# A change to a kernel

A Trainium2 kernel in Tile. Each change is traced through the code before it is run; then its result is given, and at the end why.

## The inputs

From the reference program:

~~~python
D_MODEL = 1024
BATCH = 1
SEQ = 1024
DEPTH = 1
CHUNK = 64
Q_BLOCK = 128
NORM_EPS = 1e-6
MLA_HEADS = 8
MLA_Q_RANK = 384
MLA_KV_RANK = 256
MLA_NOPE = 64
MLA_ROPE = 32
MLA_QK_DIM = MLA_NOPE + MLA_ROPE
MLA_V = 64
ROPE_THETA = 10000.0
FOX_HEADS = 8
FOX_HEAD_DIM = 64
FOX_WIDTH = FOX_HEADS * FOX_HEAD_DIM
SSM_HEADS = 16
SSM_HEAD_DIM = 64
SSM_INNER = SSM_HEADS * SSM_HEAD_DIM
SSM_GROUPS = 2
SSM_STATE = 128
SSM_CONV = 4
SSM_XBC = SSM_INNER + 2 * SSM_GROUPS * SSM_STATE
D_FF = 2816
FFN_CONV = 3
N_BRANCH = 3
MLA_OUT = MLA_HEADS * MLA_V
MLA_IN = MLA_Q_RANK + MLA_KV_RANK + MLA_ROPE
FOX_IN = 3 * FOX_WIDTH + FOX_HEADS
SSM_IN = SSM_INNER + SSM_XBC + SSM_HEADS
GATE_IN = N_BRANCH * D_MODEL
D_IN = MLA_IN + FOX_IN + SSM_IN + GATE_IN
kernel_name = "hybrid_mla_fox_ssd_gated_block"
~~~

The reference program's inputs, by name, type and shape:

~~~text
x: float32 [1, 1024, 1024]
positions: int32 [1, 1024]
norm_mix_g: float32 [1, 1024]
w_in: float32 [1, 1024, 7864]
b_gate: float32 [1, 3072]
mla_q_norm_g: float32 [1, 384]
mla_w_uq: float32 [1, 384, 768]
mla_kv_norm_g: float32 [1, 256]
mla_w_ukv: float32 [1, 256, 1024]
mla_q_gain: float32 [1, 96]
mla_k_gain: float32 [1, 96]
fox_q_gain: float32 [1, 64]
fox_k_gain: float32 [1, 64]
fox_b_f: float32 [1, 8]
ssm_conv_w: float32 [1, 4, 1536]
ssm_conv_b: float32 [1, 1536]
ssm_dt_bias: float32 [1, 16]
ssm_A_log: float32 [1, 16]
ssm_D: float32 [1, 16]
ssm_norm_g: float32 [1, 1024]
w_br_mla: float32 [1, 512, 1024]
w_br_fox: float32 [1, 512, 1024]
w_br_ssm: float32 [1, 1024, 1024]
w_out: float32 [1, 1024, 1024]
norm_ffn_g: float32 [1, 1024]
ffn_w_up: float32 [1, 1024, 5632]
ffn_conv_w: float32 [1, 3, 5632]
ffn_conv_b: float32 [1, 5632]
ffn_w_down: float32 [1, 2816, 1024]
~~~

## The kernel

This version passes the check below. Parts that the changes do not touch are left out, as marked.

~~~python
import math
from contextlib import ExitStack
import numpy as np
import concourse.bass as bass
import concourse.tile as tile
from concourse import mybir
from concourse.masks import make_identity
from concourse._compat import with_exitstack
F32 = mybir.dt.float32
F32R = mybir.dt.float32r
BF16 = mybir.dt.bfloat16
I32 = mybir.dt.int32
# ... lines 13 to 15 left out
PSUM = bass.MemoryType.PSUM
DRAM = bass.MemoryType.DRAM
P = 128
D = 1024
S = 1024
NT = S // P
# ... lines 22 to 33 left out
def block_kernel(ctx: ExitStack, tc: tile.TileContext, x, positions, norm_mix_g, w_in, b_gate,
# ... lines 35 to 39 left out
    V, A, G, T, SY = nc.vector, nc.scalar, nc.gpsimd, nc.tensor, nc.sync
# ... lines 41 to 50 left out
    keep = ("ident", "pc_f1", "pc_f2", "pc_n")
# ... lines 52 to 72 left out
    ident = const([P, P], F32, "ident")
    make_identity(nc, ident)
    cp2.tile([P, 8], F32, name="lead2", tag="lead2")
    identb = const([P, P], BF16, "identb")
    G.tensor_copy(identb, ident)
# ... lines 78 to 80 left out
    G.affine_select(out=tri, in_=ones, compare_op=ALU.is_ge, fill=0.0, base=0,
                    pattern=[[1, P]], channel_multiplier=-1)
    strict = const([P, P], F32, "strict")
    G.affine_select(out=strict, in_=ones, compare_op=ALU.is_gt, fill=0.0, base=0,
                    pattern=[[-1, P]], channel_multiplier=1)
    mssd = const([P, 4, P], BF16, "mssd")
    G.memset(mssd, 0.0)
    G.affine_select(out=mssd, in_=mssd, compare_op=ALU.is_ge, fill=NEG, base=0,
                    pattern=[[0, 4], [1, P]], channel_multiplier=-1)
    mfox = const([P, P], BF16, "mfox")
    G.memset(mfox, 0.0)
    G.affine_select(out=mfox, in_=mfox, compare_op=ALU.is_ge, fill=NEG, base=0,
                    pattern=[[-1, P]], channel_multiplier=1)
# ... lines 94 to 109 left out
    def uid(s):
        cnt[0] += 1
        return f"{s}_{cnt[0]}"
    def split(h, l, src, he=None, le=None):
        he = he or A
        le = le or V
        i = A.activation(h, src, AF.Copy) if he is A else he.tensor_copy(h, src)
        return i, le.tensor_sub(l, src, f32(h))
    def rsqrt(pool, y, v, n):
        yi = pool.tile([P, n], I32, name=uid("rs_i"), tag="rs_i")
        V.tensor_single_scalar(yi, v.bitcast(I32), 1, op=ALU.logical_shift_right)
# ... lines 121 to 142 left out
    def norm_tile(pool, tag, spool, psp, xt, gbc, h, l, t, ptag):
# ... lines 144 to 149 left out
        A.activation(xn, xt, AF.Square, accum_out=ss)
# ... lines 151 to 154 left out
        if wide:
            A.activation(xn, xg, AF.Copy, scale=r)
# ... lines 157 to 159 left out
        for g in range(2):
            pt = psp.tile([P, 4, P], F32, name=uid("pt"), tag=ptag, bufs=2)
            for j in range(4):
                k = 4 * g + j
                T.transpose(pt[:, j, :], xn[:, k * P:(k + 1) * P], ident)
            hs = h[half][:, 4 * g:4 * g + 4, c0:c0 + P]
            ls = l[half][:, 4 * g:4 * g + 4, c0:c0 + P]
            A.activation(hs, pt, AF.Copy)
# ... lines 168 to 175 left out
    psp = pjp.enter_context(TP("psb", 1, space=PSUM))
    def acc(name="acc", tag="mm"):
        return psp.tile([P, 512], F32, name=uid(name), tag=tag, bufs=4 if tag == "mm" else 2)
    def tps(shape=None):
        return psp.tile(shape or [P, 4, P], F32, name=uid("tp"), tag="tp", bufs=2)
    def rope_and_columns(rp):
# ... lines 182 to 202 left out
        G.tensor_mul(ang, pos_f.unsqueeze(2).to_broadcast([P, NT, 16]),
                     invt.unsqueeze(1).to_broadcast([P, NT, 16]))
# ... lines 205 to 234 left out
        V.scalar_tensor_tensor(out=ra, in0=rc, scalar=-1.0, in1=rc, op0=ALU.mult, op1=ALU.max)
# ... lines 236 to 238 left out
        A.activation(cos, ra, AF.Sin, bias=hpi, scale=-1.0)
# ... lines 240 to 243 left out
        pt = psp.tile([P, 84], F32, name="pcp", tag="tp", bufs=2)
        T.transpose(pt, pr, ident[0:84, 0:84])
        A.activation(pc_g, pt, AF.Copy, scale=0.5)
        for dst, srcs in ((pc_f1, (ffn_conv_w[:, 0, :], ffn_conv_w[:, 1, :])),
# ... lines 248 to 251 left out
            pt = psp.tile([P, 88], F32, name=uid("pcp"), tag="tp", bufs=2)
            T.transpose(pt, pr, ident[0:88, 0:88])
            A.activation(dst, pt, AF.Copy)
        pr = rp.tile([NK, P], F32, name="pr_n", tag="prn", bufs=1)
        SY.dma_start(pr, ssm_norm_g.rearrange("o (r p) -> (o r) p", p=P))
        pt = psp.tile([P, NK], F32, name="pcn", tag="tp", bufs=2)
        T.transpose(pt, pr, ident[0:NK, 0:NK])
        A.activation(pc_n, pt, AF.Copy)
# ... lines 260 to 277 left out
    with ExitStack() as p0:
# ... lines 279 to 283 left out
        def wsplit(pool, tag, shape, pieces):
            h = pool.tile(shape, F32R, name=tag + "h", tag=tag + "h", bufs=1)
            l = pool.tile(shape, F32R, name=tag + "l", tag=tag + "l", bufs=1)
            for k, c0, c1, srcs in pieces:
# ... lines 288 to 290 left out
                split(h[:, k, c0:c1], l[:, k, c0:c1], raw[:, 0:c1 - c0])
            return h, l
        def load_x(t):
            xt = ap_.tile([P, D], F32, name=uid("xt"), tag="xt", bufs=3)
            SY.dma_start(xt, x[0, t * P:(t + 1) * P, :])
            xts.append(xt)
        load_x(0)
        gmix = bcast(norm_mix_g[0], D, "gmix", ap_)
        norm_tile(ap_, "xn", mp, psp, xts[0], gmix, hnh, hnl, 0, "tp")
# ... lines 300 to 309 left out
        norm_tile(ap_, "xn", mp, psp, xts[1], gmix, hnh, hnl, 1, "tp")
        for t in range(NT):
            if t + 3 < NT:
                load_x(t + 3)
            if t + 2 < NT:
                norm_tile(ap_, "xn", mp, psp, xts[t + 2], gmix, hnh, hnl, t + 2, "tp")
# ... lines 316 to 327 left out
            A.activation(krs[:, t, :], p2[:, 256:288], AF.Copy)
            A.activation(small[:, t, :], p2[:, 288:312], AF.Copy)
# ... lines 330 to 339 left out
            for k0, k1 in ((0, 3), (3, 5)):
                pt = tps()
                for k in range(k0, k1):
                    T.transpose(pt[:, k - k0, :], cn[:, k * P:(k + 1) * P], ident)
                A.activation(ch[t][:, k0:k1, :], pt[:, 0:k1 - k0, :], AF.Copy)
# ... lines 345 to 353 left out
    def load_cols(pool, tag, c0, n, bufs):
        h = pool.tile([P, NK, n], F32R, name=uid(tag), tag=tag + "h", bufs=bufs)
        l = pool.tile([P, NK, n], F32R, name=uid(tag), tag=tag + "l", bufs=bufs)
        for k in range(0, NK, 2):
            raw = pool.tile([P, 2, n], F32, name=uid("raw"), tag=tag + "r", bufs=2)
            SY.dma_start(raw, w_inv[:, k:k + 2, c0:c0 + n])
            split(h[:, k:k + 2, :], l[:, k:k + 2, :], raw)
        return h, l
    with ExitStack() as pm:
# ... lines 363 to 368 left out
        def rope(eng, dst, src, t, n):
            c = cos[:, t:t + 1, :].to_broadcast([P, n, 16])
            s = sin[:, t:t + 1, :].to_broadcast([P, n, 16])
# ... lines 372 to 383 left out
        for t in range(NT):
# ... lines 385 to 387 left out
            for i in range(2):
# ... lines 389 to 392 left out
                A.activation(qn[:, 4 * i:4 * i + 4, :], p[:, :384].rearrange("p (h d) -> p h d", d=96), AF.Copy)
            for i in range(2):
# ... lines 395 to 400 left out
                A.activation(kv[:, hs, :], pv_[:, :, 0:64], AF.Copy)
                split(vv[:, hs, 0:64], vv[:, hs, 64:128], pv_[:, :, 64:128])
# ... lines 403 to 416 left out
            V.tensor_mul(qn, qn, rq[:, 0:8].unsqueeze(2).to_broadcast([P, 8, 96]))
            V.tensor_mul(kn[:, :, 0:64], kv, rq[:, 8:16].unsqueeze(2).to_broadcast([P, 8, 64]))
            qr = mp.tile([P, 8, 32], F32, name=uid("qr"), tag="qr", bufs=1)
            G.tensor_mul(qr, qn[:, :, 64:96], grq.unsqueeze(1).to_broadcast([P, 8, 32]))
            rope(G, qn[:, :, 64:96], qr, t, 8)
            krg = mp.tile([P, 1, 32], F32, name=uid("krg"), tag="krg", bufs=1)
            G.tensor_mul(krg, krs[:, t:t + 1, :], grk.unsqueeze(1))
            krr = mp.tile([P, 1, 32], F32, name=uid("krr"), tag="krr", bufs=1)
            rope(G, krr, krg, t, 1)
            G.tensor_mul(kn[:, :, 64:96], krr.to_broadcast([P, 8, 32]),
                         rq[:, 8:16].unsqueeze(2).to_broadcast([P, 8, 32]))
            for src, col, dsts in ((qn, gq_col, (q_h, q_l)), (kn, gk_col, (k_h, k_l))):
                for g in range(2):
                    pt = tps()
                    for j in range(4):
                        T.transpose(pt[:96, j, :], src[:, 4 * g + j, :], ident)
                    sh = mp.tile([96, 4, P], F32R, name=uid("sh"), tag="sh")
                    sl = mp.tile([96, 4, P], F32R, name=uid("sl"), tag="sl")
                    A.activation(sh, pt[:96, :, :], AF.Copy, scale=col)
                    V.scalar_tensor_tensor(out=sl, in0=pt[:96, :, :], scalar=col, in1=f32(sh),
                                           op0=ALU.mult, op1=ALU.subtract)
                    for dst, st in zip(dsts, (sh, sl)):
                        SY.dma_start(dst[4 * g:4 * g + 4, :, t * P:(t + 1) * P].rearrange("h d s -> d h s"), f32(st))
        for c0 in (0, 256):
            if c0:
                vcols.append(load_cols(fvp, "v", C_FQ + 1024 + c0, 256, 1))
            vh, vl = vcols[-1]
            for t in range(NT):
# ... lines 445 to 447 left out
                split(vt[:, :, 0:64], vt[:, :, 64:128], p.rearrange("p (h d) -> p h d", d=64))
# ... lines 449 to 454 left out
    dend = const([P, NT, 16], F32, "dend")
# ... lines 456 to 461 left out
    def ft(n, shape=(P, NT, 24), d=F32):
        return fp.tile(list(shape), d, name=n, tag=n)
    yv, yn, e, rec, s_, s2, q_, mn = (ft(n) for n in ("yv", "yn", "e", "rec", "s_", "s2", "q_", "mn"))
    V.tensor_add(yv, small, b24.unsqueeze(1).to_broadcast([P, NT, 24]))
    V.scalar_tensor_tensor(out=yn, in0=yv, scalar=-1.0, in1=yv, op0=ALU.mult, op1=ALU.min)
# ... lines 467 to 473 left out
        V.scalar_tensor_tensor(out=q_, in0=q_, scalar=1.0 / c, in1=s2, op0=ALU.add, op1=ALU.mult)
    V.scalar_tensor_tensor(out=q_, in0=q_, scalar=1.0, in1=s_, op0=ALU.add, op1=ALU.mult)
    V.tensor_scalar_max(mn[:, :, 8:24], yv[:, :, 8:24], 0.0)
    V.scalar_tensor_tensor(out=dt, in0=q_[:, :, 8:24], scalar=2.0, in1=mn[:, :, 8:24],
                           op0=ALU.mult, op1=ALU.add)
    lf = ft("lf", (P, NT, 8))
    V.tensor_scalar_min(mn[:, :, 0:8], yv[:, :, 0:8], 0.0)
    V.scalar_tensor_tensor(out=lf, in0=q_[:, :, 0:8], scalar=-2.0, in1=mn[:, :, 0:8],
                           op0=ALU.mult, op1=ALU.add)
    def gate_sums():
# ... lines 484 to 495 left out
        for g in range(2):
            pt = tps([8, 4, P])
            for j in range(4):
                T.transpose(pt[:, j, :], F[:, 4 * g + j, :], ident)
            split(Fh[:, 512 * g:512 * g + 512], Fl[:, 512 * g:512 * g + 512], pt.rearrange("p j s -> p (j s)"))
        neg = fp.tile([8, P], F32, name="neg", tag="neg")
        V.memset(neg, -1.0)
        for r in range(4):
            for dst, c in ((fq_l, neg), (fk_h, ones[0:8, :])):
                if (dst is fq_l) == (r < 2):
                    SY.dma_start(dst[:, 64 + r, :], f32((Fh, Fl)[r % 2]))
                else:
                    SY.dma_start(dst[:, 64 + r, :].rearrange("h (a s) -> h a s", s=P),
                                 c.unsqueeze(1).to_broadcast([8, NT, P]))
# ... lines 510 to 512 left out
        V.scalar_tensor_tensor(out=dtA, in0=dt, scalar=-1.0,
                               in1=Ab.unsqueeze(1).to_broadcast([P, NT, 16]), op0=ALU.mult, op1=ALU.mult)
# ... lines 515 to 519 left out
        for i, dst in enumerate((ea, dend, cdec)):
            A.activation(dst.rearrange("p t h -> p (t h)"), pd[:, 128 * i:128 * i + 128], AF.Exp)
        V.tensor_mul(dend, dend, dt)
# ... lines 523 to 528 left out
        pt = tps([P, P])
        T.transpose(pt, cum, ident)
        ct = fp.tile([P, 2, P], F32R, name="ct", tag="ct")
        split(ct[:, 0, :], ct[:, 1, :], pt)
        SY.dma_start(cum_d.rearrange("a r s -> r a s"), f32(ct))
    with ExitStack() as px:
        xp = px.enter_context(TP("xp", 2))
        def load512(c0):
            h = xp.tile([P, NK, 512], F32R, name=uid("w5h"), tag=f"w5h{units // NT % 2}", bufs=1)
            l = xp.tile([P, NK, 512], F32R, name=uid("w5l"), tag=f"w5l{units // NT % 2}", bufs=1)
            for k in range(0, NK, 2):
                raw = fpl.tile([P, 2, 512], F32, name=uid("raw"), tag="wr")
                SY.dma_start(raw, w_inv[:, k:k + 2, c0:c0 + 512])
                split(h[:, k:k + 2, :], l[:, k:k + 2, :], raw)
# ... lines 543 to 555 left out
        for which in (3, 0, 1, 4):
# ... lines 557 to 560 left out
            for t in range(NT):
# ... lines 562 to 573 left out
                else:
# ... lines 575 to 583 left out
                    V.tensor_mul(qn, p.rearrange("p (h d) -> p h d", d=64),
                                 r.unsqueeze(2).to_broadcast([P, 8, 64]))
                    pt = tps()
                    for j in range(4):
                        T.transpose(pt[:, j, :], qn[:, 2 * j:2 * j + 2, :].rearrange("p h d -> p (h d)"), ident)
                    col = (fq_col, fk_col)[which]
                    sh = xp.tile([P, 4, P], F32R, name=uid("fsh"), tag="fsh", bufs=1)
                    sl = xp.tile([P, 4, P], F32R, name=uid("fsl"), tag="fsl", bufs=1)
                    A.activation(sh, pt, AF.Copy, scale=col)
                    V.scalar_tensor_tensor(out=sl, in0=pt, scalar=col, in1=f32(sh),
                                           op0=ALU.mult, op1=ALU.subtract)
                    for dst, st in zip(((fq_h, fq_l), (fk_h, fk_l))[which], (sh, sl)):
                        dv_ = dst.rearrange("(a b) d s -> b d a s", b=2)
                        for b in range(2):
                            SY.dma_start(dv_[b, 0:64, :, t * P:(t + 1) * P], f32(st[64 * b:64 * b + 64, :, :]))
    pf.close()
    pjp.close()
    def load_w(pool, src, nk=NK, he=None, le=None):
        raw = pool.tile([P, nk, P], F32, name=uid("wr"), tag="wr")
        SY.dma_start(raw, src)
        h = pool.tile([P, nk, P], F32R, name=uid("wh"), tag="wh")
        l = pool.tile([P, nk, P], F32R, name=uid("wl"), tag="wl")
        split(h, l, raw, he, le)
        return h, l
    psg = ctx.enter_context(ExitStack())
    psf = psg.enter_context(TP("psfill", 2, space=PSUM))
    clk = [0.0]
    queue = []
    def later(us, fn):
        h = [clk[0] + us, uid(""), fn]
        queue.append(h)
        return h
    def run_until(us):
        while queue:
            h = min(queue, key=lambda e: e[0])
            if h[0] > us:
                return
            queue.remove(h)
            h[2]()
    def force(h):
        if h is not None and any(e is h for e in queue):
            run_until(h[0])
    class Ring:
        def __init__(self, pool, shape, dt, tag, bufs):
            self.a = (pool, shape, dt, tag, bufs)
            self.last = []
        def get(self):
            pool, shape, dt, tag, bufs = self.a
            if len(self.last) >= bufs:
                force(self.last[-bufs][0])
            self.last.append([None])
            return pool.tile(shape, dt, name=uid(tag), tag=tag, bufs=bufs), self.last[-1]
    f_t4 = Ring(fpl, [P, S], F32, "t4", 4)
    f_wr, f_wh, f_wl = (Ring(fpl, [P, NK, P], d, n, 2) for n, d in (("wr", F32), ("wh", F32R), ("wl", F32R)))
    f_ps = Ring(psf, [P, 512], F32, "mm", 2)
    def fill_load(c0):
        raw, rl = f_wr.get()
        SY.dma_start(raw, w_inv[:, :, c0:c0 + P])
        h, _ = f_wh.get()
        l, _ = f_wl.get()
        later(4.0, lambda: A.activation(h, raw, AF.Copy))
        rl[0] = later(5.3, lambda: V.tensor_sub(l, raw, f32(h)))
        return h, l, rl
    def conv_done(j, u, ul, t0):
        a, al = f_t4.get()
        t = [t0]
        def step(us, fn):
            h = later(t[0], fn)
            t[0] += us
            return h
        def tap(d, c0, c1):
            w = pc_g[:, 24 + 12 * (3 - d) + j:25 + 12 * (3 - d) + j]
            return lambda: V.scalar_tensor_tensor(out=a[:, c0:c1], in0=u[:, c0 - d:c1 - d], scalar=w,
                                                  in1=a[:, c0:c1], op0=ALU.mult, op1=ALU.add)
        def out(c0, c1):
            return lambda: V.scalar_tensor_tensor(out=u[:, c0:c1], in0=u[:, c0:c1], scalar=1.0, in1=a[:, c0:c1],
                                                  op0=ALU.add, op1=ALU.mult)
        step(1.4, lambda: G.tensor_scalar(a, u, pc_g[:, 60 + j:61 + j], pc_g[:, 72 + j:73 + j],
                                          op0=ALU.mult, op1=ALU.add))
        for d in (1, 2, 3):
            for c0, c1 in ((512, S), (d, 512)):
                step(2.0, tap(d, c0, c1))
        for c0, c1 in ((0, 512), (512, S)):
            step(1.6, lambda c0=c0, c1=c1: A.activation(u[:, c0:c1], a[:, c0:c1], AF.Tanh))
        step(1.1, out(0, 512))
        al[0] = step(1.0, out(512, S))
        ul[0] = step(0.0, lambda: SY.dma_start(xbc_d[j], u))
    def all_fill():
        conv = [("c", j, C_XBC + j * P) for j in range(12)]
        gates = [(b, j, C_G + b * D + j * P) for b in (1, 0, 2) for j in range(NK)]
        blocks = [e for n in range(12) for e in (conv[n], gates[n])] + gates[12:]
        nxt = fill_load(blocks[0][2])
        for n, (kind, j, c0) in enumerate(blocks):
            wh, wl, rl = nxt
            if n + 1 < len(blocks):
                nxt = fill_load(blocks[n + 1][2])
            force(rl[0])
            u, ul = f_t4.get()
            for half in range(2):
                ps, pl = f_ps.get()
                hs = slice(512 * half, 512 * half + 512)
                for k in range(NK):
                    for i, (a, b) in enumerate(((wh, hnh), (wh, hnl), (wl, hnh))):
                        T.matmul(ps, a[:, k, :], b[half][:, k, :], start=(k == 0 and i == 0),
                                 stop=(k == NK - 1 and i == 2))
                    if k % 2 == 1 and k < NK - 1:
                        yield 1.3
                if kind == "c":
                    fn = lambda ps=ps, hs=hs, u=u: A.activation(u[:, hs], ps, AF.Copy)
                else:
                    fn = lambda ps=ps, hs=hs, u=u, r=8 * kind + j: A.activation(
                        u[:, hs], ps, AF.Tanh, bias=pc_g[:, r:r + 1], scale=0.5)
                pl[0] = later(1.4, fn)
                if half == 1:
                    if kind == "c":
                        conv_done(j, u, ul, 2.2)
                    else:
                        ul[0] = later(2.0, lambda u=u, g=g_d[kind][j]: SY.dma_start(g, u))
                yield 1.3
    fill = all_fill()
    owed = [0.0]
    def advance(gen):
        c = next(gen, None)
        if c is not None:
            clk[0] += c
            run_until(clk[0])
        return c
    def merge(streams, fill_us):
        st = [[e[0], max(e[1], 0.01), 0.0, e[2] if len(e) > 2 else 0.0] for e in streams]
        owed[0] += fill_us
        if owed[0] > 0.65:
            st.append([fill, owed[0], 0.0, 0.0])
        while st:
            s_ = min(st, key=lambda e: e[3] + (1.0 - e[3]) * e[2] / e[1])
            if s_[0] is fill and s_[2] >= s_[1] - 0.65:
                owed[0] -= s_[2]
                st.remove(s_)
                continue
            c = advance(s_[0])
            if c is None:
                st.remove(s_)
            else:
                s_[2] += c
    class Head:
        pass
    def load_head(pool, br, h):
        o = Head()
        o.br, o.h = br, h
        t = [pool.tile([P, S], F32R, name=uid(n), tag=n) for n in ("qk0", "qk1", "qk2", "qk3")]
        if br == 0:
            parts = ((0, 0, k_h), (1, 0, k_l), (2, 0, q_h), (3, 0, q_l))
            kh, kl, qh, ql = (e[0:96] for e in t)
            o.passes = ((qh, kh), (qh, kl), (ql, kh))
        else:
            parts = ((0, 0, fk_h), (1, 0, fk_h[:, 0:64, :]), (1, 64, fk_l), (2, 0, fq_h), (2, 64, fq_h), (3, 0, fq_l))
            o.passes = ((t[2], t[1]), (t[3][0:68], t[0][0:68]))
        for i, r, src in parts:
            n = src.shape[1]
            SY.dma_start(f32(t[i][r:r + n, :]), src[h])
        return o
    def load_values(pool, o):
        o.vv = pool.tile([P, NT, P], F32R, name=uid("vv"), tag="vv")
        SY.dma_start(f32(o.vv), (v_d, fv_d)[o.br].rearrange("(t p) h c -> p t h c", p=P)[:, :, o.h, :])
    def row_chunks(i):
        n = i + 1
        if n <= 4:
            return [(0, n * P)]
        c = (n + 1) // 2 if n < 8 else 4
        return [(0, c * P), (c * P, n * P)]
    def score_row(o, i, pn):
        mask = (mmla, mfox)[o.br]
        n = i + 1
        chunks = row_chunks(i)
        p_, _ = a_pm.get()
# ... lines 758 to 761 left out
        for ci, (a, b) in enumerate(chunks):
# ... lines 763 to 768 left out
            if last:
                T.matmul(ps[:, b - a - P:b - a], identb, mask, start=False, stop=True)
            c = len(o.passes) * w / 2400
            later(c + 0.1, lambda ps=ps, ci=ci, a=a, b=b: V.reduce_max(
                nmx[:, ci:ci + 1], ps[:, :b - a], axis=AX, negate=True))
            pss.append((ps, pl))
            if not last:
                yield c
        two = len(chunks) == 2
        if two:
            later(c + 0.8, lambda: V.tensor_tensor(nmx[:, 2:3], nmx[:, 0:1], nmx[:, 1:2], op=ALU.min))
        nb = nmx[:, 2:3] if two else nmx[:, 0:1]
        for ci, (a, b) in enumerate(chunks):
            pss[ci][1][0] = later(c + 0.9 + 0.1 * ci, lambda ci=ci, a=a, b=b: A.activation(
                p_[:, a:b], pss[ci][0][:, :b - a], AF.Exp, bias=nb, accum_out=rs[:, ci:ci + 1]))
        def norm():
            if two:
                V.tensor_add(rs[:, 2:3], rs[:, 0:1], rs[:, 1:2])
            V.reciprocal(rs[:, 3:4], rs[:, 2:3] if two else rs[:, 0:1])
            G.tensor_scalar(p_[:, 0:n * P], p_[:, 0:n * P], rs[:, 3:4], 0.0, op0=ALU.mult, op1=ALU.add)
        rl[0] = later(c + 2.6, norm)
        pn.append((p_, rl))
        yield c + 0.05
    def scores(o, jp, pn):
        for i in (2 * jp, 2 * jp + 1):
            yield from score_row(o, i, pn)
    def values(o, jp, pn):
        po = o_acc[:, jp % 2, :]
        def pv(kp, th, tl):
            full = kp < jp
            k0, k1 = 2 * kp, 2 * kp + 1
            T.matmul(po, o.vv[:, k0, :], th[:, 0:256], start=kp == 0, stop=False)
            if full:
                T.matmul(po, o.vv[:, k1, :], th[:, 256:512], start=False, stop=False)
                T.matmul(po, o.vv[:, k1, :], tl[:, 256:512], start=False, stop=False)
            else:
                T.matmul(po[0:64, 128:256], o.vv[:, k1, 0:64], th[:, 256:384], start=False, stop=False)
                T.matmul(po[0:64, 128:256], o.vv[:, k1, 64:128], th[:, 256:384], start=False, stop=False)
                T.matmul(po[0:64, 128:256], o.vv[:, k1, 0:64], tl[:, 256:384], start=False, stop=False)
            T.matmul(po, o.vv[:, k0, :], tl[:, 0:256], start=False, stop=not full)
        def done():
            o1, l1 = a_o1.get()
            o2, l2 = a_o2.get()
            later(0.5, lambda: A.activation(o1, po[64:128, :], AF.Copy))
            def fin():
                V.tensor_add(o2, po[0:64, :], o1)
                SY.dma_start(att_d[o.br][o.h * 64:o.h * 64 + 64, jp * 256:jp * 256 + 256], o2)
            l1[0] = l2[0] = o_last[jp % 2] = later(0.9, fin)
        for _, rl in pn:
            force(rl[0])
        for kp in range(jp + 1):
            pt, pl = a_tp.get()
            off = 0
            for k in (2 * kp, 2 * kp + 1):
                for qi in ((0, 1) if k <= 2 * jp else (1,)):
                    T.transpose(pt[:, off:off + P], pn[qi][0][:, k * P:k * P + P], ident)
                    off += P
            th, _ = a_th.get()
            tl, _ = a_tl.get()
            c = 0.11 * off / P
            later(c + 0.05, lambda th=th, pt=pt, off=off: A.activation(th[:, :off], pt[:, :off], AF.Copy))
            pl[0] = later(c + 0.6, lambda th=th, tl=tl, pt=pt, off=off: V.tensor_sub(
                tl[:, :off], pt[:, :off], f32(th[:, :off])))
            pend.append((pv, kp, th, tl, pl, jp, done if kp == jp else None))
            yield c
            if len(pend) > PVLAG:
                run_pv()
                yield 0.44
    PVLAG = 2
    pend = []
    o_last = [None, None]
    def run_pv():
        pv, kp, th, tl, pl, jp, done = pend.pop(0)
        force(pl[0])
        if kp == 0:
            force(o_last[jp % 2])
        pv(kp, th, tl)
        if done is not None:
            done()
    def cost_s(jp, n=3):
# ... lines 849 to 856 stand in the diff
        atp_lead = atp.tile([P, 64], F32, name="lead4", tag="lead4", bufs=1)
        a_pm = Ring(atp, [P, S], F32, "pm", 6)
        a_nmx, a_rs = (Ring(atp, [P, 4], F32, n, 4) for n in ("nmx", "rs"))
        a_th, a_tl = (Ring(atp, [P, 512], F32R, n, PVLAG + 2) for n in ("pth", "ptl"))
        a_o1 = Ring(atp, [64, 256], F32, "o1", 1)
        a_o2 = Ring(atp, [64, 256], F32, "o2", 2)
        a_s = Ring(psp, [P, 512], F32, "s", 3)
        a_tp = Ring(psp, [P, 512], F32, "tp", 2)
        o_acc = psp.tile([P, 2, 256], F32, name="o", tag="o")
        with tc.manual_schedule(engines={mybir.EngineType.PE}):
            names = [(br, h) for br in range(2) for h in range(8)]
            merge([], 8.0)
            units = [(n, jp) for n in range(16) for jp in range(4)]
            heads = {0: load_head(atp, *names[0])}
            load_values(atp, heads[0])
            done = []
            for n in range(len(units) + 2):
                st, share = [], 0.0
                if n < len(units):
                    hn_, jp = units[n]
                    if jp == 0 and hn_ + 1 < 16:
                        heads[hn_ + 1] = load_head(atp, *names[hn_ + 1])
                    if jp == 3 and hn_ + 1 < 16:
                        load_values(atp, heads[hn_ + 1])
                    pn = []
                    done.append((heads[hn_], jp, pn))
                    share += cost_s(jp)
                    st.append((scores(heads[hn_], jp, pn), cost_s(jp, len(heads[hn_].passes))))
                if n >= 2:
                    share += cost_v(done[n - 2][1])
                    st.append((values(*done[n - 2]), cost_v(done[n - 2][1])))
                merge(st, FILL_ATT * share)
            while pend:
                run_pv()
                clk[0] += 0.44
                run_until(clk[0])
            run_until(clk[0] + 3.0)
    with ExitStack() as ps__:
        pool = ps__.enter_context(TP("ssp", 2))
        psp = ps__.enter_context(TP("pss", 1, space=PSUM))
        Db = bcast(ssm_D[0], 16, "Db", pool)
        ind, _ = f_t4.get()
        ind = ind[0:10, 0:512].rearrange("r (h i) -> r h i", h=4)
        G.memset(ind, 0.0)
        for r in (0, 4):
            G.affine_select(out=ind, in_=ind, compare_op=ALU.not_equal, fill=-1.0, base=-r,
                            pattern=[[-1, 4], [0, P]], channel_multiplier=1)
        seg_r = [pool.tile([10, 4, P], F32R, name=f"segr{q}", tag=f"segr{q}", bufs=1) for q in range(4)]
        seg_l = [pool.tile([10, 4, P], F32R, name=f"segl{q}", tag=f"segl{q}", bufs=1) for q in range(2)]
        for t in seg_r:
            V.tensor_copy(t, ind)
        for t in seg_l:
            V.tensor_copy(t, ones[0:10, :].unsqueeze(1).to_broadcast([10, 4, P]))
        def seg_cols(c, q):
            SY.dma_start(f32(seg_r[q][8:10, :, :]), cum_d[:, 16 * c + 4 * q:16 * c + 4 * q + 4, :])
        def seg_rows(c):
            for a in range(2):
                SY.dma_start(f32(seg_l[c % 2][4 * a:4 * a + 4, :, :]),
                             cum_d[a, 16 * c:16 * c + 16, :].rearrange("(q h) s -> h q s", h=4))
        def load_bc(o, c):
            o.bc = pool.tile([P, 4, P], F32, name=uid("bc"), tag="bc", bufs=3)
            SY.dma_start(o.bc, xbc_d[8:12, :, c * P:c * P + P].rearrange("j p s -> p j s"))
        def load_xs(o, c):
            o.xs, _ = f_t4.get()
            o.xs = o.xs.rearrange("p (j s) -> p j s", j=8)
            SY.dma_start(o.xs, xbc_d[0:8, :, c * P:c * P + P].rearrange("j p s -> p j s"))
        def hb(t, c, hs=slice(0, 16)):
            return t[:, c, hs].unsqueeze(2).to_broadcast([P, hs.stop - hs.start, 64])
        def ssd_a(o, c):
            if c + 1 < NT:
# ... lines 927 to 940 stand in the diff
                             start=True, stop=False)
                    T.matmul(pse, identb, mssd.rearrange("p h i -> p (h i)"), start=False, stop=True)
                    if c + 1 < NT:
                        seg_cols(c + 1, 2 * g + q)
                    E = pool.tile([P, 4, P], F32, name=uid("E"), tag="E")
                    A.activation(E, pse.rearrange("p (h i) -> p h i", h=4), AF.Exp)
                    V.tensor_mul(E, E, cbm.unsqueeze(1).to_broadcast([P, 4, P]))
                    Eh, El = (pool.tile([P, 4, P], F32R, name=uid(n), tag=n, bufs=4) for n in ("Eh", "El"))
# ... lines 949 to 976 stand in the diff
            for g in range(2):
                hs = slice(8 * g, 8 * g + 8)
                for q in range(2):
                    py = psp.tile([P, 4, P], F32, name=uid("py"), tag="py", bufs=2)
                    for hh in range(4):
                        h, (Eh, El) = 8 * g + 4 * q + hh, o.E[2 * g + q]
                        T.matmul(py[:, hh, :], Eh[:, hh, :], o.xdt[:, h, :], start=True, stop=False)
                        T.matmul(py[:, hh, 0:64], El[:, hh, :], o.xdt[:, h, 0:64], start=False, stop=True)
                    h4 = slice(8 * g + 4 * q, 8 * g + 4 * q + 4)
                    V.tensor_add(o.y[:, h4, :], o.y[:, h4, :], py[:, :, 0:64])
# ... lines 987 to 993 stand in the diff
                    V.tensor_add(o.y[:, hs, :], o.y[:, hs, :], tmp)
                    yield 0.86
            if c + 1 < NT:
# ... lines 997 to 1003 stand in the diff
                        V.tensor_copy(o.hst[:, hs, :], psv)
                    else:
                        V.tensor_mul(o.hst[:, hs, :], prev.hst[:, hs, :], hb(cdec, c, hs))
                        V.tensor_add(o.hst[:, hs, :], o.hst[:, hs, :], psv)
                    yield 0.86
            yf = o.y.rearrange("p h d -> p (h d)")
            V.scalar_tensor_tensor(out=yf, in0=yf, scalar=0.5, in1=zt, op0=ALU.mult, op1=ALU.mult)
            o.yT = pool.tile([P, 8, P], F32, name=uid("yT"), tag="yT", bufs=1)
            ss = pool.tile([P, 1], F32, name=uid("yss"), tag="yss")
            A.activation(o.yT.rearrange("p j s -> p (j s)"), yf, AF.Square, accum_out=ss)
            v = pool.tile([P, 1], F32, name=uid("yv1"), tag="yv1")
            V.tensor_scalar(v, ss, 1.0 / D, EPS, op0=ALU.mult, op1=ALU.add)
            r = pool.tile([P, 1], F32, name=uid("yr1"), tag="yr1")
            rsqrt(pool, r, v, 1)
            A.activation(yf, yf, AF.Copy, scale=r)
# ... lines 1019 to 1025 stand in the diff
                yield 0.44
            SY.dma_start(ys_d[:, :, c * P:c * P + P].rearrange("j p s -> p j s"), o.yT)
        with tc.manual_schedule(engines={mybir.EngineType.PE}):
            obj = {c: Head() for c in range(NT)}
            load_bc(obj[0], 0)
            seg_rows(0)
# ... lines 1032 to 1042 stand in the diff
                    st.append((ssd_b(obj[c - 1], c - 1, obj.get(c - 2)), 6.6, 0.25 if c < NT else 0.1))
                merge(st, FILL_SSD[c])
            for _ in range(4):
                if advance(fill) is None:
                    break
    mix.close()
    with ExitStack() as pe_:
        mgs = [pe_.enter_context(TP(f"mg{i}", 1)) for i in range(4)]
        mp_ = pe_.enter_context(TP("mgp", 1))
        psp = pe_.enter_context(TP("pse", 6, space=PSUM))
        merged = [mgs[j // 2].tile([P, S], F32, name=f"mg{j}", tag=f"mg{j}") for j in range(NK)]
        while advance(fill) is not None:
            pass
        run_until(clk[0] + 100.0)
        mh, ml = alloc_hn()
        for b, wsrc, nk in ((1, w_br_fox, 4), (0, w_br_mla, 4), (2, w_br_ssm, 8)):
            ah, al = [], []
            for k in range(nk):
                raw = fpl.tile([P, S], F32, name=uid("ar"), tag="t4", bufs=4)
                SY.dma_start(raw, ys_d[k] if b == 2 else att_d[b][k * P:k * P + P, :])
                h = mp_.tile([P, S], F32R, name=uid("ah"), tag="ah", bufs=8)
                l = mp_.tile([P, S], F32R, name=uid("al"), tag="al", bufs=8)
                if b == 2:
                    A.activation(h, raw, AF.Copy, scale=pc_n[:, k:k + 1])
                    V.scalar_tensor_tensor(out=l, in0=raw, scalar=pc_n[:, k:k + 1], in1=f32(h),
                                           op0=ALU.mult, op1=ALU.subtract)
                else:
                    split(h, l, raw)
                ah.append(h)
                al.append(l)
            wv = wsrc[0].rearrange("(k p) c -> p k c", p=P)
            for j in range(NK):
                wh, wl = load_w(fpl, wv[:, :, j * P:j * P + P], nk)
                g = fpl.tile([P, S], F32, name=uid("gl"), tag="t4", bufs=4)
                SY.dma_start(g, g_d[b][j])
                for half in range(2):
                    hs = slice(512 * half, 512 * half + 512)
                    ps = psp.tile([P, 512], F32, name=uid("ybr"), tag="half")
                    mm3(ps, lambda k: wh[:, k, :], lambda k: wl[:, k, :],
                        lambda k: ah[k][:, hs], lambda k: al[k][:, hs], nk)
                    m = merged[j][:, hs]
                    V.scalar_tensor_tensor(out=m if b == 1 else g[:, hs], in0=g[:, hs], scalar=1.0, in1=ps,
                                           op0=ALU.add, op1=ALU.mult)
                    if b == 0:
                        G.tensor_add(m, m, g[:, hs])
                    if b == 2:
                        V.tensor_add(m, m, g[:, hs])
                        i0 = A.activation(mh[half][:, j, :], m, AF.Copy, scale=0.5)
                        i1 = V.scalar_tensor_tensor(out=ml[half][:, j, :], in0=m, scalar=0.5,
                                                    in1=f32(mh[half][:, j, :]), op0=ALU.mult, op1=ALU.subtract)
                        if j == NK - 1 and half == 0:
                            last = (i0, i1)
    psg.close()
    fp3 = ctx.enter_context(TP("fill3", 1, side="right"))
    turn = [0]
    def whl():
        turn[0] += 1
        pool, bufs = (fp3, 1) if turn[0] % 3 == 0 else (fpl, 2)
        return (pool.tile([P, NK, P], F32R, name=uid(n), tag=n, bufs=bufs) for n in ("wh", "wl"))
    pt3 = ExitStack()
    t3p = pt3.enter_context(TP("t3p", 1, side="right"))
    T3f = t3p.tile([P, 4, 512], F32, name="T3f", tag="T3f")
    psp = ctx.enter_context(TP("psf", 1, space=PSUM))
    h2h, h2l = mh, ml
    def norm2(t, xt):
        xn = fpl.tile([P, D], F32, name=uid("xn"), tag="t4", bufs=4)
        ss = t3p.tile([P, 1], F32, name=uid("nss"), tag="nss", bufs=2)
        A.activation(xn, xt, AF.Square, accum_out=ss)
        v = t3p.tile([P, 1], F32, name=uid("nv"), tag="nv", bufs=2)
        V.tensor_scalar(v, ss, 1.0 / D, EPS, op0=ALU.mult, op1=ALU.add)
        r = t3p.tile([P, 1], F32, name=uid("nr"), tag="nr", bufs=2)
        rsqrt(t3p, r, v, 1)
        V.scalar_tensor_tensor(out=xn, in0=xt, scalar=r, in1=gff, op0=ALU.mult, op1=ALU.mult)
        half, c0 = t // 4, (t % 4) * P
        cs = slice(c0, c0 + P)
        pts = []
        for g in range(2):
            pt = psp.tile([P, 4, P], F32, name=uid("pt"), tag="mm", bufs=2)
            for j in range(4):
                k = 4 * g + j
                T.transpose(pt[:, j, :], xn[:, k * P:(k + 1) * P], ident)
            pts.append(pt)
            if half == 0 or g == 1:
                hs = h2h[half][:, 4 * g:4 * g + 4, cs]
                A.activation(hs, pt, AF.Copy)
                V.tensor_sub(h2l[half][:, 4 * g:4 * g + 4, cs], pt, f32(hs))
        if half == 1:
            b12 = xrp.tile([P, 4, P], F32, name=uid("b12"), tag="b12", bufs=1)
            A.activation(b12, pts[0], AF.Copy)
# ... lines 1132 to 1136 left out
            A.activation(hs, b12, AF.Copy)
            V.tensor_sub(h2l[1][:, 0:4, cs], b12, f32(hs))
    upv = ffn_w_up[0].rearrange("(k p) c -> p k c", p=P)
    def raws(i):
        out_ = []
        for j in (i, i + NFF):
            raw = fpl.tile([P, NK, P], F32, name=uid("wr"), tag="wr", bufs=2)
            SY.dma_start(raw, upv[:, :, j * P:j * P + P])
            out_.append(raw)
        return out_
    def halves(raw, n=NK):
# ... lines 1148 to 1151 left out
        split(h, l, raw)
# ... lines 1153 to 1160 left out
    def bank(name):
        return psp.tile([P, 512], F32, name=uid(name), tag="up", bufs=6)
    pairs = list(range(NFF))
# ... lines 1164 to 1170 left out
    for nh in range(2):
        hl = []
        for kk in range(2):
            h, l = (ops[4 if nh else 2 * kk + i].tile([P, 4, 512], F32R, name=uid(n), tag=f"{n}{nh}{kk}")
                    for i, n in enumerate(("woh", "wol")))
            hl.append((h, l))
            for k in range(0, 4, 2):
# ... lines 1178 to 1180 left out
                if nh == 0:
                    for i in range(2):
                        e = split(h[:, k + i, :], l[:, k + i, :], raw[:, i, :])
                    if kk == 0 and k == 2:
                        pass
                else:
                    split(h[:, k:k + 2, :], l[:, k:k + 2, :], raw)
        oh.append([hl[k // 4][0][:, k % 4, :] for k in range(NK)])
        ol.append([hl[k // 4][1][:, k % 4, :] for k in range(NK)])
# ... lines 1190 to 1195 left out
    head = [psp.tile([P, 512], F32, name=uid("wo"), tag="up", bufs=6) for _ in range(3)]
# ... lines 1197 to 1203 left out
    for t, nh in units:
# ... lines 1205 to 1218 left out
        p = head[t] if early else psp.tile([P, 512], F32, name=uid("wo"), tag="up", bufs=6)
# ... lines 1220 to 1237 left out
    pcb = ExitStack()
    upb = pcb.enter_context(TP("upb", 1))
# ... lines 1240 to 1247 left out
    def keep_p1(n):
        done_[n] = upb.tile([P, S], F32, name=uid("cg"), tag="cg", bufs=FIRST)
        A.activation(done_[n][:, 512:], a_[n], AF.Copy)
    def p2(n):
        product(a_[n], first[n], 4, *B21, first=False)
        A.activation(done_[n][:, 0:512], a_[n], AF.Copy)
# ... lines 1254 to 1259 left out
    cbp = pcb.enter_context(TP("cb", 1))
    cbh = cbp.tile([P, 12, 512], F32R, name="cbh", tag="cbh")
    cbl = cbp.tile([P, 12, 512], F32R, name="cbl", tag="cbl")
    upa = pcb.enter_context(TP("upa", 1))
    T2, T3, T4 = [(rows(cbh, k), rows(cbl, k)) for k in (0, 4, 8)]
    tf = [T3f[:, k, :] for k in range(4)]
    def t_split(t):
        for k in range(4):
            i = A.activation(t[0][k], tf[k], AF.Copy)
# ... lines 1269 to 1279 left out
    def tmp(name, bufs=1):
        return upa.tile([P, 512], F32, name=uid(name), tag=name, bufs=bufs)
    def finish_pair(i, cg, cv):
        av = []
        for j, c in ((i, cg), (i + NFF, cv)):
# ... lines 1285 to 1290 left out
            av.append(a)
# ... lines 1292 to 1298 left out
    A.activation(f1, b0, AF.Copy)
    product(b0, hB, 4, *B21, first=False)
    cv = fpl.tile([P, S], F32, name=uid("cv"), tag="t4", bufs=4)
    A.activation(cv[:, 0:512], b0, AF.Copy)
# ... lines 1303 to 1317 left out
    for n, i in list(enumerate(pairs))[1:]:
# ... lines 1319 to 1322 left out
        else:
# ... lines 1324 to 1327 left out
            A.activation(cg[:, 512:], a0, AF.Copy)
# ... lines 1329 to 1346 left out
        A.activation(e5, c0_, AF.Copy)
        e7 = tmp("e7")
        A.activation(e7, d0, AF.Copy)
# ... lines 1350 to 1358 left out
        if not early:
            A.activation(cg[:, 0:512], a0, AF.Copy)
# ... lines 1361 to 1377 left out
    def load_step(n):
# ... lines 1379 to 1393 left out
        blocks = {"P1": ((0, 0),), "P2": ((0, 1),), "P5": ((1, 0), (1, 1)), "P6": ((0, 0),), "P3": ((0, 1),),
                  "P7": ((0, 0), (1, 0)), "P4": ((1, 1),)}[name]
        for x_, rc in zip((x0, *x1), blocks):
# ... lines 1397 to 1406 left out
        split(h, l, src)
        return h, l
    loaded = [load_step(n) for n in range(EARLY)]
    pcb.close()
# ... lines 1411 to 1415 left out
    def group(name):
        out_ = []
        for m in range(4):
            tg, bf = ("mm", 2) if m < 2 and name != "P5" else ("up", 6)
            out_.append(psp.tile([P, 512], F32, name=uid("dn"), tag=tg, bufs=bf))
# ... lines 1421 to 1431 left out
    for pi, name in enumerate(steps):
# ... lines 1433 to 1442 left out
        for k in range(NFH):
            n = pi * NFH + k
            if n >= EARLY:
                loaded.append(load_step(n))
# ... lines 1447 to 1458 left out
        for m in range(4):
            if name == "P1":
                A.activation(X_[m], ps[m], AF.Copy)
            elif name == "P6":
                V.tensor_add(X_[m], ps[m], X_[m])
            elif name == "P5":
                A.activation(Y_[m], ps[m], AF.Copy)
# ... lines 1466 to 1486 left out
def kernel(**inputs):
# ... lines 1488 to 1493 left out
    for name in _INS:
        a = np.ascontiguousarray(inputs[name])
        arrays[f"in_{name}_dram"] = a
        args.append(nc.dram_tensor(f"in_{name}_dram", a.shape, _mybir.dt.from_np(a.dtype), kind="ExternalInput").ap())
    for i, (shape, dtype) in enumerate(_OUTS):
        d = _mybir.dt.from_np(np.dtype(dtype))
        args.append(nc.dram_tensor(f"out_{i}_dram", shape, d, kind="ExternalOutput").ap())
# ... lines 1501 to 1504 left out
~~~

## The check

Each version is built for the chip and then run in the instruction-level simulator with its race detector on. The run must end, and the outputs must be finite and agree with the reference within bounds. A version can fail by a data race, a semaphore race, a deadlock, NaN or inf, wrong values, a read of memory that it has not written, or a refusal by the build. The simulator fills memory that was never written with NaN and refuses most reads of bytes that still belong to an earlier tile. Tile gives a tile its slot at its first write; tiles of one tag take their slots in the order in which the code first writes them, while other ready work may be reordered; a deadlock over slots is found when the kernel is built.

## Change 1, to the kernel above

~~~diff
--- before.py
+++ after.py
@@ -849,8 +849,8 @@
         return sum(n * max(b - a, 256) / 2400 for i in (2 * jp, 2 * jp + 1) for a, b in row_chunks(i)) + 0.1
     def cost_v(jp):
         return 0.88 * jp + 0.33 + 0.39
-    FILL_ATT = 1.08
-    FILL_SSD = [10.6] * 8 + [12.0, 30.0]
+    FILL_ATT = 1.0
+    FILL_SSD = [11.0] * 8 + [11.0, 15.0]
     with ExitStack() as pt__:
         atp = pt__.enter_context(TP("atp", 2))
         psp = pt__.enter_context(TP("psa", 1, space=PSUM))
@@ -927,14 +927,34 @@
                 seg_rows(c + 1)
                 load_bc(obj[c + 1], c + 1)
             xT = pool.tile([P, D], F32, name=uid("xT"), tag="xT", bufs=1)
+            for g in range(2):
+                pt = psp.tile([P, 512], F32, name=uid("stp"), tag="ts", bufs=2)
+                for j in range(4):
+                    T.transpose(pt[:, j * P:j * P + P], o.xs[:, 4 * g + j, :], ident)
+                A.activation(xT[:, 512 * g:512 * g + 512], pt, AF.Copy)
+                yield 0.44
+            if c + 1 < NT:
+                load_xs(obj[c + 1], c + 1)
+            xv = xT.rearrange("p (h d) -> p h d", d=64)
+            o.xdt = pool.tile([P, 16, P], F32R, name=uid("xdt"), tag="xdt")
+            xd = pool.tile([P, 16, 64], F32, name=uid("xd"), tag="xd", bufs=1)
+            V.tensor_mul(xd, xv, hb(dt, c))
+            split(o.xdt[:, :, 0:64], o.xdt[:, :, 64:128], xd)
+            o.xdd = pool.tile([P, 16, 64], F32, name=uid("xdd"), tag="xdd", bufs=1)
+            V.tensor_mul(o.xdd, xv, hb(dend, c))
+            o.y = pool.tile([P, 16, 64], F32, name=uid("y"), tag="y", bufs=3)
+            V.tensor_mul(o.y, xv, Db.unsqueeze(2).to_broadcast([P, 16, 64]))
             o.E = []
+            o.bT = pool.tile([P, 2, P], F32, name=uid("bT"), tag="bT")
             for g in range(2):
                 hs = slice(8 * g, 8 * g + 8)
                 pcb = psp.tile([P, 512], F32, name=uid("pcb"), tag="seg", bufs=2)
                 T.matmul(pcb[:, 0:P], o.bc[:, g, :], o.bc[:, 2 + g, :], start=True, stop=True)
                 cbm = pool.tile([P, P], F32, name=uid("cbm"), tag="cbm")
+                T.transpose(pcb[:, P:2 * P], o.bc[:, g, :], ident)
                 V.tensor_mul(cbm, pcb[:, 0:P], tri)
-                yield 0.22
+                A.activation(o.bT[:, g, :], pcb[:, P:2 * P], AF.Copy)
+                yield 0.33
                 for q in range(2):
                     pse = psp.tile([P, 512], F32, name=uid("pse"), tag="seg", bufs=2)
                     T.matmul(pse, seg_l[c % 2][:, 2 * g + q, :], seg_r[2 * g + q].rearrange("r h i -> r (h i)"),
@@ -949,28 +969,6 @@
                     split(Eh, El, E)
                     o.E.append((Eh, El))
                     yield 0.43
-                pt = psp.tile([P, 512], F32, name=uid("stp"), tag="tp", bufs=1)
-                for j in range(4):
-                    T.transpose(pt[:, j * P:j * P + P], o.xs[:, 4 * g + j, :], ident)
-                A.activation(xT[:, 512 * g:512 * g + 512], pt, AF.Copy)
-                yield 0.44
-            if c + 1 < NT:
-                load_xs(obj[c + 1], c + 1)
-            o.bT = pool.tile([P, 2, P], F32, name=uid("bT"), tag="bT")
-            pt = psp.tile([P, 256], F32, name=uid("stp"), tag="tp", bufs=1)
-            for g in range(2):
-                T.transpose(pt[:, g * P:g * P + P], o.bc[:, g, :], ident)
-            A.activation(o.bT, pt.rearrange("p (g n) -> p g n", g=2), AF.Copy)
-            xv = xT.rearrange("p (h d) -> p h d", d=64)
-            o.xdt = pool.tile([P, 16, P], F32R, name=uid("xdt"), tag="xdt")
-            xd = pool.tile([P, 16, 64], F32, name=uid("xd"), tag="xd", bufs=1)
-            V.tensor_mul(xd, xv, hb(dt, c))
-            split(o.xdt[:, :, 0:64], o.xdt[:, :, 64:128], xd)
-            o.xdd = pool.tile([P, 16, 64], F32, name=uid("xdd"), tag="xdd", bufs=1)
-            G.tensor_mul(o.xdd, xv, hb(dend, c))
-            o.y = pool.tile([P, 16, 64], F32, name=uid("y"), tag="y", bufs=3)
-            G.tensor_mul(o.y, xv, Db.unsqueeze(2).to_broadcast([P, 16, 64]))
-            yield 0.22
         def ssd_b(o, c, prev):
             zt, _ = f_t4.get()
             SY.dma_start(zt, z_d[c * P:c * P + P, :])
@@ -987,7 +985,7 @@
                     V.tensor_add(o.y[:, h4, :], o.y[:, h4, :], py[:, :, 64:128])
                     yield 0.8
                 if prev is not None:
-                    po = psp.tile([P, 512], F32, name=uid("pof"), tag="st")
+                    po = psp.tile([P, 512], F32, name=uid("pof"), tag="ts", bufs=2)
                     T.matmul(po, o.bc[:, 2 + g, :], prev.hst[:, hs, :], start=True, stop=True)
                     tmp = pool.tile([P, 8, 64], F32, name=uid("yo"), tag="yo", bufs=1)
                     V.tensor_mul(tmp, po.rearrange("p (h d) -> p h d", d=64), hb(ea, c, hs))
@@ -997,7 +995,7 @@
                 o.hst = pool.tile([P, 16, 64], F32, name=uid("hst"), tag="hst")
                 for g in range(2):
                     hs = slice(8 * g, 8 * g + 8)
-                    ps_ = psp.tile([P, 512], F32, name=uid("pst"), tag="st")
+                    ps_ = psp.tile([P, 512], F32, name=uid("pst"), tag="ts", bufs=2)
                     T.matmul(ps_, o.bT[:, g, :], o.xdd[:, hs, :], start=True, stop=True)
                     psv = ps_.rearrange("p (h d) -> p h d", d=64)
                     if prev is None:
@@ -1019,7 +1017,7 @@
         def ssd_c(o, c):
             yf = o.y.rearrange("p h d -> p (h d)")
             for g in range(2):
-                pt = psp.tile([P, 512], F32, name=uid("stp"), tag="tp", bufs=1)
+                pt = psp.tile([P, 512], F32, name=uid("stp"), tag="ts", bufs=2)
                 for j in range(4):
                     T.transpose(pt[:, j * P:j * P + P], yf[:, (4 * g + j) * P:(4 * g + j + 1) * P], ident)
                 A.activation(o.yT[:, 4 * g:4 * g + 4, :], pt.rearrange("p (j s) -> p j s", j=4), AF.Copy)
@@ -1032,11 +1030,11 @@
             for q in range(4):
                 seg_cols(0, q)
             load_xs(obj[0], 0)
-            merge([], 6.0)
+            merge([], 10.0)
             for c in range(NT + 2):
                 st = []
                 if c < NT:
-                    st.append((ssd_a(obj[c], c), 3.4))
+                    st.append((ssd_a(obj[c], c), 3.26))
                 if 0 <= c - 2 < NT:
                     st.append((ssd_c(obj[c - 2], c - 2), 0.88, 0.6 if c <= NT else 0.9))
                 if 0 <= c - 1 < NT:
~~~

### Trace

1. Hunks in order.
 - `FILL_ATT` 1.08 → 1.0, `FILL_SSD` resized: how far the `fill` generator gets in each phase.
 - `ssd_a`: the xT/xdt/xdd/y block and `load_xs` move ahead of the E loop. Their PSUM moves from tag "tp" (1) to "ts" (2). xdd and y move from `G` to `V`. The bT transposes go into columns P:2P of `pcb` (tag "seg").
 - The old block is removed.
 - `ssd_b`: `pof` and `pst` go from "st" to "ts".
 - `ssd_c`: `stp` goes from "tp" to "ts".
 - Prologue: `merge([], 6.0)` → 10.0, and the `ssd_a` cost becomes 3.26.

2. PSUM space. psfill "mm" takes 2 banks. Pool pss held seg 2, tp 1, st 1, py 2 = 6 and now holds seg 2, ts 2, py 2 = 6. The total is 8 of 8 banks, and each tile is 2 KiB.

3. Does the transpose into `pcb[:, P:2*P]` hurt the matmul result in columns 0:P? Both write the same bank on PE, in order. The Trainium skill's page on PSUM says that `first_mm` clears bits, not data, and the matmul group has already stopped. `V.tensor_mul(cbm, ...)` comes after the transpose in the code, and V and A then read the one tile; Tile orders two engines on one bank. bT has both halves written before `ssd_b` reads `o.bT[:, g, :]`. Closed.

4. Is V legal for xdd and y? The inputs xT, dend and Db are SBUF fp32 at partition 0, and so are the outputs. The operands are legal, and V is not shut out of anything that G could reach.

5. Could "ts" or the single xdd slot lock PE, which is in manual order? In merge c+1 the xdd(c+1) write waits for `pst` of `ssd_b(c)`, emitted in that same merge. No PE instruction of `ssd_a(c+1)` reads xdd(c+1). xT(c+1) needs only the readers of xT(c), freed in merge c. The ts readers (xT copy, tmp multiply, hst, yT copy) need tiles whose producers come earlier in PE order. bT has two slots, y three, xdt two. No cycle appears.

6. Could the earlier `load_xs(c+1)` hold a t4 slot too long (4 slots)? After that get, merge c adds at most about two fill `u` tiles (11 µs is about 8.5 yields, 8 per gate block). `ssd_a(c+1)` is first in the next `st`, so its g = 0 transposes are emitted first; its g = 1 ones follow two fill yields, which may get one more `u`. That is at most 3 later gets, under 4. Closed.

7. Now the fill amounts. Which fill work must be emitted before the SSD prologue? `load_bc(obj[0], 0)` runs `SY.dma_start(o.bc, xbc_d[8:12, :, c * P:c * P + P]...)`, so rows 8 to 11 must already be stored. The writer is `ul[0] = step(0.0, lambda: SY.dma_start(xbc_d[j], u))` in `conv_done`. Blocks alternate conv[n], gates[n], so conv j = 11 is block index 22.

8. Length of a block. Each half yields 1.3 after k = 1, 3, 5 and once at its end, so 4 yields; a block has 8 yields, or 10.4 µs. `conv_done` for block 22 is called in advance 23·8 = 184, before its last yield.

9. The delay from `conv_done` to the store. It starts at 2.2, then 1.4 for G, six taps at 2.0 = 12.0, two tanh at 1.6 = 3.2, then 1.1 and 1.0. The DMA is queued at clk + 20.9.

10. Fill supplied before the prologue. `cost_s` with n = 3:
 - jp 0: 3·512/2400 + 0.1 = 0.74.
 - jp 1: 3·896/2400 + 0.1 = 1.22.
 - jp 2: 3·1408/2400 + 0.1 = 1.86.
 - jp 3: 3·1920/2400 + 0.1 = 2.50.
 The sum is 6.32 per head. `cost_v` is 0.72, 1.60, 2.48, 3.36, a sum of 8.16. Sixteen heads give 14.48·16 = 231.68. With `merge([], 8.0)`, the old total is 8 + 1.08·231.68 = 258.2 and the new one 8 + 231.68 = 239.68. Leftover in `owed` stays within about 0.65. At 1.3 per advance the old code makes about 198 advances and the new code about 184.

11. In the old code advance 184 comes some 19 µs of fill before the end, and attention costs add about as much to `clk`, so the 20.9 passes inside the phase. In the new code advance 184 falls in the last merge (n = 65, fill about 3.36), or is not reached. After it there remain at most a few µs of the merge, the `pend` drain (at most two runs at 0.44), and `run_until(clk[0] + 3.0)`. Together that is well under 20.9. Only the first one to three steps of the j = 11 convolution can have been emitted.

12. Does some `force` emit the store anyway? `ind, _ = f_t4.get()` forces `last[-4]`. The latest gets are u20, a20, u21, u22, a22, so that entry is a20, already run. Nothing else printed between the attention block and `load_bc` touches the queue. The extra `merge([], 10.0)` comes after `load_bc(obj[0], 0)`. Its first advance gets u23 and forces u22, which does emit the store, but later in program order than the load.

13. Effect. The first `o.bc` load reads `xbc_d[11]` with no earlier write of that row in the printed code; Tile can only order the later store behind this read. Row 11 is `o.bc[:, 3, :]`, used in `pcb` for g = 1 at c = 0, so the bytes reach cbm, Eh and y. Rows 8 to 10 are safe: conv 10 was called at advance 168, about 21 fill µs earlier. Chunks c ≥ 1 load after the prologue merge and are safe. The declaration of `xbc_d` is left out, but no other writer is printed.

14. Weighing. Space, operands, "ts", the shared `pcb` bank and the t4 ring close. What remains is fixed at trace time and so certain on every schedule: the chunk 0 load of `xbc_d[8:12]` comes before the store of row 11. The forecast is a read of unwritten DRAM, whose NaN would otherwise spread into the SSD output.

Verdict before the run: it reads memory that it has not written, or goes out of bounds (chance of passing: 9 in 100).

### Result

The version produced NaN or inf.

~~~text
NonfiniteError: xbc_d_77 has 16384 nan elements, 25%
~~~

## Trying a fix

Steps 11 to 13 found this fault: the 16384 NaN elements, 25% of the read named in `xbc_d_77`, match row 11 of the four in `load_bc(obj[0], 0)`. The repair must emit its queued store, 20.9 past `conv_done`, before that load; the final attention flush can do so.

~~~diff
--- before.py
+++ after.py
@@ -891,5 +891,5 @@
                 clk[0] += 0.44
                 run_until(clk[0])
-            run_until(clk[0] + 3.0)
+            run_until(clk[0] + 21.0)
     with ExitStack() as ps__:
         pool = ps__.enter_context(TP("ssp", 2))
~~~

The supply of 239.68 gives 184 advances and leaves 0.48 in `owed`, so advance 184 has called `conv_done` for j = 11. Its store is due 20.9 after that clock; flushing to 21.0 emits it before the load. All queued work reads matmuls already emitted, and the order in the queue stays. The margin is only one advance. A hidden slot wait in the moved SSD block is the remaining risk, though the t4 and "ts" counts close. Chance of passing: 82 in 100.

The patched version passed the check.

The passing run confirms that flushing to 21.0 puts the row 11 store before the chunk 0 load; the patched version was not run on a chip. The patch cures the fault and keeps the new fill amounts. It only emits the last convolution steps earlier: without it the first advance of `merge([], 10.0)` forces them all, as step 12 says. "The margin is only one advance": advance 184 is the last supplied, so none is spare. By the code, the same flush directly before `load_bc(obj[0], 0)` would also serve (not run). The pass does not prove the moved SSD block alone.

## Why change 1 failed

By the code, a queued store is emitted only when `run_until` reaches its time, as `clk` advances, in a flush past `clk[0]`, or through a `force`, and Tile orders conflicting accesses by program order. Before the change, `FILL_ATT = 1.08` supplied about 258.2, early enough. A chip would be harmed (not run): its first-chunk load would take whatever DRAM held, since the store follows the load.

The trace in hindsight. The forecast named the right cause, though the run reported it as NaN and not as a read of unwritten memory. Step 12 decided it, with steps 8 to 11 supplying the count; recounted, the cost sums, the delay and the entry forced by the `ind` get hold. Step 11 left open whether advance 184 is reached; 239.68 less 239.2 leaves 0.48, so it is, in the last merge. The passing run of the patched version, whose single edit lengthens the flush, bears out step 13. Step 13 rests on the left-out declaration of `xbc_d`, and step 11 on an estimate for the old schedule.

To carry over. When a tuning constant sets how much deferred work is emitted per phase, count the generator's advances and queued delays to the last store that the next phase reads, and check that it is emitted before that load in program order.
